# A change to a kernel

A Trainium2 kernel in Tile. Each change is traced through the code before it is run; then its result is given, and at the end why.

## The inputs

From the reference program:

~~~python
D_MODEL = 2048
BATCH = 1
SEQ = 256
DEPTH = 2
N_EVEN = (DEPTH + 1) // 2
N_ODD = DEPTH // 2
N_MEM = 256
ROPE_THETA = 500000.0
ROT_FRAC = 4
EPS = 1e-6
Q_BLOCK = 128
MLA_HEADS = 8
MLA_Q_RANK = 512
MLA_KV_RANK = 256
MLA_NOPE = 128
MLA_ROPE = 64
MLA_V = 128
MOBA_HEADS = 8
MOBA_DH = 128
MOBA_BLOCK = 256
MOBA_TOPK = 3
MOBA_QCHUNK = 32
SWA_HEADS = 16
SWA_KV_HEADS = 2
SWA_DH = 64
SWA_WINDOW = 128
DIL_HEADS = 6
DIL_DH = 128
DIL_PATTERNS = ((128, 1), (512, 4), (2048, 16))
MEM_HEADS = 4
MEM_DH = 128
MEMQ_W = MEM_HEADS * MEM_DH
EVEN_VW = MLA_HEADS * MLA_V + MOBA_HEADS * MOBA_DH + MEMQ_W
EVEN_SPLITS = (MLA_Q_RANK, MLA_KV_RANK, MLA_ROPE, 3 * MOBA_HEADS * MOBA_DH, MEMQ_W, EVEN_VW)
EVEN_IN = sum(EVEN_SPLITS)
ODD_VW = SWA_HEADS * SWA_DH + DIL_HEADS * DIL_DH + MEMQ_W
ODD_SPLITS = ((SWA_HEADS + 2 * SWA_KV_HEADS) * SWA_DH, 3 * DIL_HEADS * DIL_DH, MEMQ_W, ODD_VW)
ODD_IN = sum(ODD_SPLITS)
kernel_name = "hybrid_mla_moba_swa_dilated_memory"
def setup_inputs(seed: int = 0) -> dict:
    key = jax.random.key(seed)
    ks = jax.random.split(key, 20)
    def dense(k, shape):
        return jax.random.normal(k, shape, jnp.float32) * shape[-2] ** -0.5
    def gain(k, shape):
        return 1.0 + 0.02 * jax.random.normal(k, shape, jnp.float32)
    return {
        "x": jax.random.normal(ks[0], (BATCH, SEQ, D_MODEL), jnp.float32),
        "mem": jax.random.normal(ks[1], (BATCH, N_MEM, D_MODEL), jnp.float32),
        "ev_norm_g": gain(ks[2], (N_EVEN, D_MODEL)),
        "ev_w_in": dense(ks[3], (N_EVEN, D_MODEL, EVEN_IN)),
        "ev_q_norm_g": gain(ks[4], (N_EVEN, MLA_Q_RANK)),
        "ev_w_uq": dense(ks[5], (N_EVEN, MLA_Q_RANK, MLA_HEADS * (MLA_NOPE + MLA_ROPE))),
        "ev_kv_norm_g": gain(ks[6], (N_EVEN, MLA_KV_RANK)),
        "ev_w_ukv": dense(ks[7], (N_EVEN, MLA_KV_RANK, MLA_HEADS * (MLA_NOPE + MLA_V))),
        "ev_mem_norm_g": gain(ks[8], (N_EVEN, D_MODEL)),
        "ev_w_mem_kv": dense(ks[9], (N_EVEN, D_MODEL, 2 * MEMQ_W)),
        "ev_w_out": dense(ks[10], (N_EVEN, EVEN_VW, D_MODEL)),
        "od_norm_g": gain(ks[11], (N_ODD, D_MODEL)),
        "od_w_in": dense(ks[12], (N_ODD, D_MODEL, ODD_IN)),
        "od_sinks": 0.5 * jax.random.normal(ks[13], (N_ODD, SWA_HEADS), jnp.float32),
        "od_mem_norm_g": gain(ks[14], (N_ODD, D_MODEL)),
        "od_w_mem_kv": dense(ks[15], (N_ODD, D_MODEL, 2 * MEMQ_W)),
        "od_w_out": dense(ks[16], (N_ODD, ODD_VW, D_MODEL)),
        "final_norm_g": gain(ks[17], (D_MODEL,)),
    }
def setup_inputs(seed=0):
    import zlib
    import numpy as np
    out = dict(_drawn_inputs(seed))
    spreads = {}
    factors = {'ev_norm_g': 8.0,
     'ev_q_norm_g': 8.0,
     'ev_kv_norm_g': 8.0,
     'ev_mem_norm_g': 8.0,
     'od_norm_g': 8.0,
     'od_sinks': 180.256,
     'od_mem_norm_g': 8.0,
     'final_norm_g': 22.65}
    for name, (base, spread) in spreads.items():
        noise = np.random.default_rng([zlib.crc32(name.encode()), seed]).standard_normal(out[name].shape)
        drawn = base * np.exp(spread * noise) if base else spread * noise
        out[name] = __import__('jax').numpy.asarray(drawn.astype(out[name].dtype))
    for name, factor in factors.items():
        out[name] = (out[name] * factor).astype(out[name].dtype)
    return out
~~~

## The kernel

This version passes the check below. Parts that the changes do not touch are left out, as marked.

~~~python
from collections import deque
from contextlib import ExitStack
import numpy as np
import concourse.bass as bass
import concourse.tile as tile
from concourse import mybir
from concourse._compat import with_exitstack
F32 = mybir.dt.float32
F32R = mybir.dt.float32r
AF = mybir.ActivationFunctionType
OP = mybir.AluOpType
PSUM = bass.MemoryType.PSUM
DRAM = bass.MemoryType.DRAM
S = 256
D = 2048
EPS = 1e-6
NEG = -1e30
HB = 4
RB = 4
AHEAD = HB - 1
NQK = 7
NSPL = 4
# ... lines 23 to 28 stand in the diff
class Grp:
    def __init__(self, mat, cols, kt, rows=None):
        self.mat, self.cols, self.kt, self.rows = mat, cols, kt, rows
        self.nc = len(cols[0])
        cut = (kt + 2) // 4 * 2
        self.order = [(c, k) for ks in ((0, cut), (cut, kt)) for c in range(len(cols)) for k in range(*ks, 2)]
        self.sizes = [2 * self.nc] * len(self.order)
    def pack(self, mats):
        w = mats[self.mat] if self.rows is None else mats[self.mat][self.rows]
        w = [w[:, c].reshape(self.kt, 128, self.nc) for c in self.cols]
        return np.stack([w[c][k:k + 2].transpose(1, 0, 2) for c, k in self.order]).reshape(-1)
# ... lines 40 to 57 left out
    def add(name, mat, cols, kt=16, rows=None):
        p.append((name, Grp(mat, [np.concatenate(cols)], kt, rows)))
# ... lines 60 to 112 left out
C_LAY = 512
NLAY = 1408
MASK0, MASK1 = 1024, 512
G_EV, G_EVM, G_OD, G_ODM, G_Q, G_KV = 0, 16, 32, 48, 64, 68
def _consts():
# ... lines 118 to 126 left out
        return np.concatenate([a[h] for a in t for h in range(2)], axis=1)
# ... lines 128 to 134 left out
    def blocks(m):
        m = np.stack([m[0:128, 0:128], m[128:256, 0:128], m[128:256, 128:256]], 1)
        return m.reshape(128, 3, 32, 4).transpose(0, 3, 1, 2).reshape(128, 384)
    l0[:, MASK0:MASK0 + 384] = blocks(np.where(dist >= 0, f(0), f(NEG)))
    l1 = c[:, C_LAY + NLAY:]
    l1[:, 0:MASK1] = rope(16, 16, 8)
    l1[:, MASK1:MASK1 + 384] = blocks(np.where((dist >= 0) & (dist <= 127), f(0), f(NEG)))
    cnt = ((dist >= 0) & (dist <= 128)).astype(f) + ((dist >= 0) & (dist % 4 == 0)) \
        + ((dist >= 0) & (dist % 16 == 0))
# ... lines 144 to 153 stand in the diff
    small = ctx.enter_context(tc.tile_pool(name="small", bufs=1))
    ps = ctx.enter_context(tc.tile_pool(name="ps", bufs=1, space=PSUM))
    dram = ctx.enter_context(tc.tile_pool(name="dram", bufs=1, space=DRAM))
    ctx.enter_context(tc.manual_schedule())
    class Free:
        def __init__(self, name, n, shape, pool=None, dt=F32):
            self.name = name
            self.free = deque((pool or pers).tile(shape, dt, name=f"{name}{i}") for i in range(n))
            self.low = n
        def get(self):
            assert self.free, f"no {self.name} left"
            t = self.free.popleft()
            self.low = min(self.low, len(self.free))
            return t
        def put(self, t):
            self.free.append(t)
    pers.tile([128, LEAD], F32, name="lead")
    bufA = pers.tile([128, 18, 512], F32R, name="bufA")
    bufB = pers.tile([128, 20, 512], F32R, name="bufB")
    cst = small.tile([128, C_LAY], F32, name="cst")
    lay = small.tile([128, NLAY], F32, name="lay")
    gn = small.tile([128, 70], F32, name="gn")
    snk = small.tile([128, 2, 16], F32, name="snk")
    ones = small.tile([128, 128], F32, name="ones")
    hx = small.tile([128, 2], F32, name="hx")
    warm = small.tile([128, 2], F32, name="warm")
    mhalf = small.tile([128, 2], F32, name="mhalf")
    rm = small.tile([128, 2], F32, name="rm")
    kpe = [None, bufA[:, 16, :], bufA[:, 17, :]]
    kc = [None, bufB[:, 16, :]]
    vz = small.tile([128, 2, 128], F32, name="vz")
    vzr = bufB[:, 19, :].rearrange("p (a s c) -> p a s c", a=2, s=2)
    qk = Free("qk", NQK, [128, 256])
    big = Free("big", NLAND, [128, 1024])
    vr = Free("vr", 2, [128, 1024], dt=F32R)
    spl = Free("spl", NSPL, [128, 512], dt=F32R)
# ... lines 190 to 198 stand in the diff
    wds = Free("wd", 4, [256 * 512], dram)
    def wtile(tag, n=256, bufs=2):
        return (small if n < 256 else work).tile([128, n], F32, name=tag, tag=tag, bufs=bufs)
# ... lines 202 to 204 left out
    for name, g in plan:
# ... lines 206 to 232 left out
    X, XB = {}, {}
# ... lines 234 to 241 left out
    def issue(it):
        if it[0] in "we":
            i = it[1]
            n = sizes[i]
            t = wp.tile([128, 1024], F32, name="raw", tag="raw", bufs=RB)
            src = bass.AP(tensor=wall.tensor, offset=wall.offset + offs[i], ap=[[n, 128], [1, n]])
# ... lines 248 to 251 left out
        elif it[0] in "mq":
            t = big.get() if it in lent else wp.tile([128, 1024], F32, name="raw", tag="raw", bufs=RB)
            src = (memT, memT, xT)[it[1]] if it[0] == "m" else (xr, memr)[it[1]]
# ... lines 255 to 291 left out
    HALVES = slice(0, 512), slice(512, 1024)
    def mem_part(raw, dst, gc, kt, k):
# ... lines 294 to 300 stand in the diff
        hi, lo = (wp.tile([128, 1024], F32R, name=h, tag=h, bufs=HB) for h in ("hi", "lo"))
# ... lines 302 to 308 stand in the diff
                part(HALVES[k])
        done_with(stream[1], m)
# ... lines 311 to 313 left out
    def consume(it, late=False):
        if it[0] in "we":
            i = it[1]
            n = sizes[i]
            raw = raws.pop(it)
            if it[0] == "e":
                k = 4 * early.index(i)
                hi, lo = (bufB[:, r:r + 2, :].rearrange("p a b -> p (a b)") for r in (k, k + 2))
            else:
                hi, lo = (wp.tile([128, 1024], F32R, name=h, tag=h, bufs=HB) for h in ("hi", "lo"))
            cuts = HALVES if i == 1 else (slice(0, n),)
            for c in cuts:
                nc.scalar.activation(hi[:, c], raw[:, c], AF.Copy)
# ... lines 327 to 333 stand in the diff
                later.append(sub)
            else:
                sub()
        elif it[0] == "m":
            _, L, j = it
            raw = raws.pop(it)
            gc, dst = ((G_EVM, bufB), (G_ODM, bufA), (G_EV, bufA))[L]
            for k in range(4):
                mem_part(raw, dst, gc, 4 * j + k, k)
            done_with(it, raw)
        elif it[0] == "q":
            _, u, j = it
            raw = raws.pop(it)
            for t in range(2):
                rowsq(raw[:, 512 * t:512 * t + 512], (ss, ssm)[u][:, t, j:j + 1])
            nsq[u] += 1
            st8["inflight"] -= 1
    GF, nsq = [], [0, 0]
    def ensure(n, late=False):
        n = min(n, npieces)
        while n not in splits and st8["use"] < len(stream) and (n < npieces):
            it = stream[st8["use"]]
            consume(it, late and it == ("w", n))
# ... lines 357 to 363 stand in the diff
        ctl["heads"] += 1
        yield from g
        ctl["heads"] -= 1
    def g_call():
        ctl["meet"] = ctl["tick"] + 1
        yield
    def g_meet():
        for _ in range(WAIT):
            if ctl["meet"] == ctl["tick"]:
                return
            yield
    def run_bg():
        ctl["tick"] += 1
        ctl["gap"] += 1
# ... lines 378 to 388 stand in the diff
            mmring.popleft()["force"]()
        mmring.append({})
        return ps.tile([128, 512], F32, name="mm", tag="mm", bufs=4), mmring[-1]
    def g_evac(slots, evac):
        it = evac()
# ... lines 394 to 402 stand in the diff
        while left:
            try:
# ... lines 405 to 409 left out
    def step(halves):
        i = ctl["i"]
        ensure(i)
        done = []
        halves(*splits[i], 0, done)
        while later:
# ... lines 416 to 421 stand in the diff
        del splits[i]
# ... lines 423 to 428 stand in the diff
    def run(name, xv, evac):
        nm, g = plan[pos["g"]]
        assert nm == name, (nm, name)
        pos["g"] += 1
        cur = {}
        n = g.nc
        def piece(c, k0):
            def mm(hi, lo, half, done):
# ... lines 437 to 450 left out
                if kt == g.kt - 1:
                    (p0, s0), (p1, s1) = cur[c, 0], cur[c, 1]
                    e = evac[c] if isinstance(evac, list) else evac
                    done.append(g_evac([s0, s1], lambda: e([p0, p1])))
# ... lines 455 to 457 left out
    def split(src, dst):
        hi, lo = (dst[:, 0], dst[:, 1]) if len(dst.shape) == 3 else (dst[:, 0:256], dst[:, 256:512])
        if len(src.shape) == 3:
# ... lines 461 to 467 stand in the diff
            self.v = land["t"][:, 0:256 * n].rearrange("p (g s j) -> p s g j", g=8, s=n)[:, s]
        def drop(self):
            self.land["n"] -= 1
            if self.land["n"] == 0:
                big.put(self.land["t"])
    def rows_of(p, n):
        return p.rearrange("p (s i b) -> p b s i", s=n, b=4)
    def laid_out(W, n):
# ... lines 476 to 484 stand in the diff
            nc.scalar.activation(o, p, AF.Copy, scale=r[:, t:t + 1])
    def rope_rows(W, n, s0, s1, kind, t):
        tab, m, w, k = {"d": (cst, 8, 32, 128), "c": (lay, 4, 16, 128), "r": (lay, 8, 8, 256)}[kind]
        per = 32 // w
        if kind == "r":
            v = W[:, 0:128 * n].rearrange("p (b g h i) -> p b g h i", b=4, h=2, i=8)[:, :, 2 * s0:2 * s1]
            x1, x2 = v[:, :, :, 0], v[:, :, :, 1]
            g = 2 * (s1 - s0)
        else:
            v = W[:, 0:128 * n].rearrange("p (b g i) -> p b g i", b=4, i=w)[:, :, per * s0:per * s1, 0:m]
            g = per * (s1 - s0)
        cs, sn = (tab[:, 2 * k * i + k * t:2 * k * i + k * t + k].rearrange("p (b g i) -> p b g i", b=4, i=m)
# ... lines 497 to 503 stand in the diff
            mul(A, x1, cs)
# ... lines 505 to 518 stand in the diff
                rope_rows(Ws[t], n, *k, t)
            yield
        while L is None and not big.free:
            yield
# ... lines 523 to 529 stand in the diff
        nc.sync.dma_start(d[0:256 * w].rearrange("(t p f) -> p t f", t=2, p=128),
                          L[:, 0:2 * w].rearrange("p (t f) -> p t f", t=2))
        for _ in range(5):
            yield
        nc.sync.dma_start(L[:, 0:2 * w].rearrange("p (g f) -> p g f", g=8),
                          d[0:256 * w].rearrange("(g p f) -> p g f", g=8, p=128))
        wds.put(d)
        for _ in range(6):
            yield
        land = {"t": L, "n": n}
        done([Part(land, s, n) for s in range(n)])
    def rows(kinds, done, r=None):
        n = len(kinds)
        n0 = n - kinds.count("g")
        ropes = [(kinds.index(k), kinds.rindex(k) + 1, k) for k in "dcr" if k in kinds]
        def evac(cur):
            Ws = []
            while len(wide.free) < 2:
                yield
            for t in range(2):
                Ws.append(wide.get())
# ... lines 551 to 576 stand in the diff
        yield
        yield from g_rstd(acc, col, n)
    def scaled_split(t, gcol, dst):
        g = gn[:, gcol:gcol + 1]
# ... lines 581 to 592 stand in the diff
            yield
        while len(wide.free) < 2:
            yield
        Ws = [wide.get(), wide.get()]
        for t in range(2):
            copy(laid_out(Ws[t], 4), rows_of(x[:, 512 * t:512 * t + 512], 4), None, t)
            yield
        yield from g_land(Ws, 4, [], XT.append, x)
    def g_split_x(dst, flag):
        for j in range(4):
            while len(XT) <= j:
                yield
            for k in range(4):
                t, kt = XT[j][k], 4 * j + k
                yield from scaled_split(t.v, G_OD + kt, dst[:, kt, :])
                t.drop()
                flag.append(kt)
    Y, SG, OT = {}, {}, {}
    def put_y(kt, y):
        dst, done = Y["buf"][:, kt, :], Y["done"]
        yield from split(y, dst)
        done.add(kt)
    def g_finish(kt, po):
# ... lines 616 to 622 stand in the diff
            yield
            yield from put_y(kt, y)
        else:
            t = osg.get()
            nc.scalar.activation(t, po[:, 0:256], AF.Copy)
            banks.put(po)
            OT[kt] = t
    def g_gate(kt, sg):
# ... lines 631 to 637 stand in the diff
            yield
            yield from put_y(kt, y)
        else:
            SG[kt] = sg
    def gates(kts, parts):
        for i, (kt, p) in enumerate(zip(kts, parts)):
            launch(after(i, g_gate(kt, p)))
    def cuts3(P):
        return [(c, laid_out(P, 3)[:, :, s]) for c, s in ((slice(0, 128), slice(0, 1)), (slice(128, 384), slice(1, 3)))]
# ... lines 647 to 663 stand in the diff
            nc.scalar.activation(P, rows_of(sc[:, c], 2) if mask is None else P, AF.Exp, bias=s[:, 2 + t:3 + t], scale=scale,
                                 accum_out=s[:, 4 + t:5 + t])
        if sink is not None:
# ... lines 667 to 677 stand in the diff
        nc.sync.dma_start(c.rearrange("(p f) -> p f", p=128), P[:, 0:128 * n])
        for _ in range(4):
            yield
        nc.sync.dma_start(P[:, 0:128 * n].rearrange("p (a f) -> p a f", a=4),
                          c.rearrange("(a p f) -> p a f", a=4, p=128))
        pds.put(d)
        for _ in range(5):
            yield
    def g_causal_T(P, r, out):
        while not pw.free:
            yield
# ... lines 689 to 698 stand in the diff
        hi, lo = PT[:, 0:256], PT[:, 256:512]
        p = P.rearrange("p (a s j) -> p s a j", a=4, s=3)
        parts = [v.rearrange("p (s a j) -> p s a j", a=4, s=2) for v in (hi, lo)]
# ... lines 702 to 708 stand in the diff
        gs = []
        for t in range(2):
            while not pw.free:
                yield
            w = pw.get()
# ... lines 714 to 720 stand in the diff
            next(gs[t])
# ... lines 722 to 726 left out
        while not (ptp.free and spl.free):
            yield
        hi, lo = ptp.get(), spl.get()
        p = [P[t][:, 0:256].rearrange("p (a s j) -> p s a j", a=4, s=2) for t in range(2)]
        parts = [v.rearrange("p (s t a j) -> p t s a j", t=2, s=2, a=4) for v in (hi, lo)]
        out.append((hi, lo))
        for t in range(2):
# ... lines 734 to 740 stand in the diff
        while len(spl.free) < len(raws) or len(qf.free) < len(plain):
            yield
        gs = []
        for t in plain:
            f = qf.get()
            out.append(f)
            nc.scalar.activation(f.rearrange("p (g j) -> p g j", j=32), t.v[:, 0:4], AF.Copy)
        for t, r, c in raws:
            u = spl.get()
# ... lines 750 to 767 left out
    def pv_causal(po, v, T, st=True, sp=True):
        pv3(po[:, 0:256], v[0:2], T[0:2], st, False)
        nc.tensor.matmul(po[:, 128:256], v[2], T[2], start=False, stop=sp, skip_group_check=True)
    class Val:
        def __init__(self, n, mem=False, u=None):
            self.n, self.ready, self.given, self.mem = n, True, u is not None, mem
            self.us = [u] if self.given else []
# ... lines 775 to 795 left out
    def g_causal(kt, raws, pe, V, vo, mask, scale, free):
        R = []
        yield from g_split([(t, r, (128, 0, 128)[i]) for i, (t, r) in enumerate(raws)], R, [t for t, r in raws[0::2]])
# ... lines 799 to 801 left out
        b, P = banks.get(), pp.get()
# ... lines 803 to 816 left out
        T = []
# ... lines 818 to 832 left out
    def g_swa(j, q, kc, scale):
        B, T, R = [], [], []
# ... lines 835 to 840 left out
        P = [pp.get() for s in range(2)]
# ... lines 842 to 877 left out
    def g_mem(kt, q, k, V, vo):
        while not V.ready:
            yield
        R = []
# ... lines 882 to 886 left out
        b, P = banks.get(), [pp.get(), pp.get()]
# ... lines 888 to 892 left out
        T = []
# ... lines 894 to 911 left out
    def after(n, g):
        for _ in range(n):
            yield
        yield from g
    def v_evac(V, c0=0, n=512, r=None):
        def evac(cur):
            yield from V.take()
            src = [p[:, c0:c0 + n] for p in cur]
            hi, lo = (v[:, 0:n] for v in V.parts[0])
            for o, t in ((hi, 0), (V.second[:, 0:n], 1)):
                if r is None:
                    nc.scalar.activation(o, src[t], AF.Copy)
                else:
# ... lines 925 to 933 stand in the diff
        for t in range(2):
            nc.scalar.activation(V.parts[t][0], src[t], AF.Copy, scale=rm[:, t:t + 1])
# ... lines 936 to 949 stand in the diff
    for i in range(2):
# ... lines 951 to 954 left out
        return lambda kt: buf[:, kt, :]
# ... lines 956 to 961 stand in the diff
    ss = small.tile([128, 2, 5], F32, name="ss")
    ssm = small.tile([128, 2, 4], F32, name="ssm")
    rx = small.tile([128, 2], F32, name="rx")
    rc = small.tile([128, 2, 2], F32, name="rc")
# ... lines 966 to 972 stand in the diff
        rflag.append(1)
    def g_m0():
        yield from g_rows(1, ssm, D, rm)
# ... lines 976 to 978 left out
        while len(wide.free) < 2:
            yield
        Ws = [wide.get(), wide.get()]
# ... lines 982 to 985 left out
        V = Val(4, True)
# ... lines 987 to 996 left out
    def g_mems(V0=None):
        while len(KM) < 4 or len(QM) < 4 or (V0 is None and len(VM) < 3):
            yield
        V = V0 or VM[2]
# ... lines 1001 to 1018 left out
    def c_evac(i, n, gc, kt):
# ... lines 1020 to 1022 left out
        def c_split(parts):
# ... lines 1024 to 1026 left out
            for k in range(0, m + 2, 2):
                for g in gs[max(k - 2, 0):k + 2]:
                    next(g, None)
                for p in parts[max(k - 2, 0):k]:
# ... lines 1031 to 1034 left out
        def evac(cur):
            s = wtile("st", 8, 16)
            for t in range(2):
                nc.scalar.activation(wtile("e", 512, 2)[:, 0:n], cur[t][:, 0:n], AF.Square, scale=rx[:, t:t + 1],
                                     accum_out=s[:, t:t + 1])
# ... lines 1040 to 1046 stand in the diff
                    yield
                Ws.append(wide.get())
                o = laid_out(Ws[t], m + i)
                copy(o[:, :, 0:m], rows_of(cur[t][:, 0:n], m), R, t, t == 1)
                if i:
                    src = cur[t][:, n:n + 64].rearrange("p (i b) -> p b i", b=4)
                    for h in range(2):
                        copy(o[:, :, m, 16 * h:16 * h + 16], src, rx, t)
                yield
            launch(g_land(Ws, m + i, [(m, m + 1, "r")] if i else [], landed))
# ... lines 1057 to 1082 left out
        while g not in KN or not QR:
# ... lines 1084 to 1091 left out
    for g in range(2):
        V = Val(4, u=None if g else bufB[:, 14:16, :].rearrange("p a b -> p (a b)"))
# ... lines 1094 to 1109 left out
    for g in range(2):
        V = Val(4)
        run(f"bv{g}", xv(bufA), v_evac(V, r=rx))
        for i in range(2):
            run(f"bqk{g}{i}", xv(bufA), rows("dddd", lambda p, h=4 * g + 2 * i, V=V: kq_done(h, V, p), rx))
    for g in range(2):
        run(f"gC{g}", xv(bufA), rows("gggg", lambda p, g=g: gates(range(8 + 4 * g, 12 + 4 * g), p)))
    def yv(order):
        buf, done = Y["buf"], Y["done"]
# ... lines 1119 to 1124 stand in the diff
    def wo_evac(xi, j):
# ... lines 1126 to 1132 stand in the diff
            if xi == 1:
                nc.sync.dma_start(x1d[j], XB[xi, j])
# ... lines 1135 to 1139 left out
    def final_gain(o, x, j):
        for h in range(2):
            c = slice(256 * h, 256 * h + 256)
            nc.gpsimd.tensor_tensor(o[:, c], x[:, c], GF[2 * j + h], op=OP.mult)
    XT = []
    run("wo00", yv(KORD0), [wo_evac(1, j) for j in range(2)])
# ... lines 1146 to 1152 stand in the diff
        yield
        yield
        yield from g_rstd(ss, rx, D)
        half(rx)
        yield from g_split_x(bufB, x1flag)
    launch(g_x1())
    KM, QM = [], []
    Y["buf"], Y["done"] = bufA, set()
    YM = 14
    run("mk1", xv(bufA), rows("pppp", KM.extend, rm))
    V = Val(4, True)
    run("mv1", xv(bufA), lambda cur: vm_split(V, cur))
    launch(g_mems(V))
# ... lines 1166 to 1180 stand in the diff
        queue.append(g_swa(j, t, kc, 64.0 ** -0.5))
    def dil(h, k, q):
        queue.append(g_causal(8 + h, [(q, ALL), (k, ALL)], None, V0 if h < 3 else V1, 128 * (h % 3),
                              lay[:, MASK1 + 384:MASK1 + 768], 128.0 ** -0.5, [q, k]))
    def g_kc(p):
        t = kc[0] = qk.get()[:, 0:128]
        yield from split(p.v, kc[1])
        nc.scalar.activation(t.rearrange("p (g j) -> p g j", j=32), p.v[:, 0:4], AF.Copy)
        p.drop()
    def p0(p):
# ... lines 1191 to 1209 left out
    for name, kinds, done in (("p0", "cccc", p0), ("p1", "gggg", lambda p: gates(range(14, 18), p)),
# ... lines 1211 to 1214 left out
                              ("p9", "ggg", lambda p: gates(range(11, 14), p))):
        run(name, xv(bufB), rows(kinds, done, rx) if kinds else v_evac(V1, 0, 384, rx))
# ... lines 1217 to 1223 stand in the diff
            yield
        x = X[2, 3][:, t, :]
        s = wtile("st", 8, 16)
# ... lines 1227 to 1262 stand in the diff
    y1 = yv(KORD1)
    n = len(plan[-1][1].sizes)
    for t in range(2):
        p, slot = mmtile()
        slot["force"] = lambda: None
        for i in range(n):
            ensure(npieces - n + i)
            hi, lo = splits[npieces - n + i]
            for h in range(2):
# ... lines 1272 to 1276 left out
                nc.tensor.matmul(p, xh, lo[:, w], start=False, stop=False, skip_group_check=True)
                nc.tensor.matmul(p, xl, hi[:, w], start=False, stop=i + h == n, skip_group_check=True)
                while later:
# ... lines 1280 to 1284 left out
            launch(g_last(0, p, 2))
    while active:
# ... lines 1287 to 1292 stand in the diff
    return np.ascontiguousarray(a.reshape(2, 128, 4, 512).transpose(2, 1, 0, 3).reshape(4, 128, 1024))
def kernel(**inputs):
    import concourse.bacc as _bacc
    from concourse.bass_utils import run_bass_kernel_spmd as _run
    a = {k: np.asarray(v) for k, v in inputs.items()}
    mats = {k: a[k][0] for k in ("ev_w_in", "ev_w_uq", "ev_w_ukv", "ev_w_mem_kv", "ev_w_out",
                                 "od_w_in", "od_w_mem_kv", "od_w_out")}
    wall = np.concatenate([g.pack(mats) for _, g in _plan()])
# ... lines 1301 to 1322 left out
~~~

## The check

Each version is built for the chip and then run in the instruction-level simulator with its race detector on. The run must end, and the outputs must be finite and agree with the reference within bounds. A version can fail by a data race, a semaphore race, a deadlock, NaN or inf, wrong values, a read of memory that it has not written, or a refusal by the build. The simulator fills memory that was never written with NaN and refuses most reads of bytes that still belong to an earlier tile. Tile gives a tile its slot at its first write; tiles of one tag take their slots in the order in which the code first writes them, while other ready work may be reordered; a deadlock over slots is found when the kernel is built. The race detector takes semaphore waits and drains, with what follows from them, as order. Queue order serves between TensorE's matmuls and transposes, except in the row-tile case below; on another engine it does not order a compute instruction's write after an earlier compute instruction's read, whatever the distance. It also counts as data races, when nothing orders them, two engines on one PSUM bank and 32-partition quadrant, reads included; two matmuls from different row tiles of one tiling mode into one bank and quadrant; and two Pool instructions in which different Q7 cores both read or both write the same 16 partitions, the cores being counted from each operand's start partition. A wait on an engine's compute instruction covers its earlier compute instructions. Most reads of SBUF or PSUM bytes last written under another tensor's name are refused, padding included.

## Change 1, to the kernel above

~~~diff
--- before.py
+++ after.py
@@ -23,6 +23,7 @@
 XIN, XSQ, MSQ = 9, 16, 24
 LEAD = 32
 WAIT = 10
+SHARE, SAVED = 800, 800
 NLAND = 8
 def _cols(start, n=128):
     return np.arange(start, start + n)
@@ -144,10 +145,20 @@
     ln = np.log(np.maximum(cnt, 1.0).astype(np.float64)) * np.sqrt(128.0)
     l1[:, MASK1 + 384:MASK1 + 768] = blocks(np.where(cnt > 0, ln, NEG).astype(f))
     return c
+class Meter:
+    def __init__(self, engine):
+        self.engine, self.spent = engine, 0
+    def __getattr__(self, name):
+        f = getattr(self.engine, name)
+        def call(out, *a, **k):
+            self.spent += 100 + int(np.prod(out.shape[1:]))
+            return f(out, *a, **k)
+        return call
 @with_exitstack
 def body(ctx, tc, xr, xT, memT, memr, wall, gains, fing, sinks, consts, out):
     nc = tc.nc
     plan = _plan()
+    vec = Meter(nc.vector)
     pers = ctx.enter_context(tc.tile_pool(name="pers", bufs=1))
     wp = ctx.enter_context(tc.tile_pool(name="wp", bufs=1))
     work = ctx.enter_context(tc.tile_pool(name="work", bufs=1))
@@ -190,9 +201,10 @@
     osg = qk
     pp = Free("P", 8, [128, 384], work)
     ptp = Free("PT", 3, [128, 512], work, F32R)
-    banks = Free("at", 4, [128, 512], ps)
+    banks = Free("at", 3, [128, 512], ps)
     x1d = dram.tile([4, 128, 1024], F32, name="x1d")
     pw = Free("W", 1, [128, 384], work)
+    pw.put(ps.tile([128, 512], F32, name="W1"))
     wide = Free("wide", 2, [128, 512], work)
     qf = Free("qf", 4, [128, 128], work)
     pds = Free("pd", 8, [128 * 384], dram)
@@ -294,7 +306,7 @@
         m = raw[:, 256 * k:256 * (k + 1)]
         g = gn[:, gc + kt:gc + kt + 1]
         nc.scalar.activation(dst[:, kt, 0:256], m, AF.Copy, scale=g)
-        nc.vector.scalar_tensor_tensor(dst[:, kt, 256:512], m, g, dst[:, kt, 0:256].bitcast(F32),
+        vec.scalar_tensor_tensor(dst[:, kt, 256:512], m, g, dst[:, kt, 0:256].bitcast(F32),
                                        op0=OP.mult, op1=OP.subtract)
     def consume_first():
         w, m = raws.pop(stream[0]), raws.pop(stream[1])
@@ -302,7 +314,7 @@
         splits[0] = (hi, lo)
         def part(c):
             nc.scalar.activation(hi[:, c], w[:, c], AF.Copy)
-            nc.vector.tensor_tensor(lo[:, c], w[:, c], hi[:, c].bitcast(F32), op=OP.subtract)
+            vec.tensor_tensor(lo[:, c], w[:, c], hi[:, c].bitcast(F32), op=OP.subtract)
         for k in range(4):
             mem_part(m, bufB, G_EVM, k, k)
             if k < 2:
@@ -327,7 +339,7 @@
             splits[i] = (hi, lo)
             def sub():
                 for c in cuts:
-                    nc.vector.tensor_tensor(lo[:, c], raw[:, c], hi[:, c].bitcast(F32), op=OP.subtract)
+                    vec.tensor_tensor(lo[:, c], raw[:, c], hi[:, c].bitcast(F32), op=OP.subtract)
                 st8["inflight"] -= 1
                 dma_ahead()
             if late:
@@ -357,7 +369,8 @@
             st8["use"] += 1
             dma_ahead()
     active, queue = [], deque()
-    ctl = {"i": 0, "gap": 0, "pace": 4, "max": 6, "heads": 0, "tick": 0, "meet": -1}
+    ctl = {"i": 0, "gap": 0, "pace": 4, "max": 6, "heads": 0, "tick": 0, "meet": -1, "share": 0}
+    urgent = set()
     def launch(g):
         active.append(g)
     def head(g):
@@ -378,11 +391,17 @@
         if queue and ctl["heads"] < ctl["max"] and ctl["gap"] >= ctl["pace"]:
             active.append(head(queue.popleft()))
             ctl["gap"] = 0
+        ctl["share"] = min(ctl["share"] + SHARE, SAVED)
         for g in list(active):
+            if ctl["share"] < 0 and g not in urgent:
+                continue
+            spent = vec.spent
             try:
                 next(g)
             except StopIteration:
                 active.remove(g)
+                urgent.discard(g)
+            ctl["share"] -= vec.spent - spent
     mmring = deque()
     def mmtile():
         if len(mmring) == 4:
@@ -394,9 +413,20 @@
         left = [1]
         def force():
             if left:
+                print('FORCE', plan[pos['g']-1][0], ctl['tick'])
                 left.clear()
+                n_ = 0
                 for _ in it:
-                    pass
+                    n_ += 1
+                    if n_ > 1000:
+                        print("pos", pos, plan[pos["g"]-1][0], "heads", ctl["heads"], "queue", len(queue), [(f.name, len(f.free)) for f in (banks, pp, ptp, spl, vr, big, qk)], [getattr(g, "gi_frame", None) and g.gi_code.co_name for g in active])
+                        for g in active:
+                            f=g
+                            st=[]
+                            while f is not None and hasattr(f,'gi_frame') and f.gi_frame:
+                                st.append((f.gi_code.co_name,f.gi_frame.f_lineno)); f=f.gi_yieldfrom
+                            print(st)
+                        raise SystemExit
         for r in slots:
             r["force"] = force
         yield
@@ -416,6 +446,7 @@
             later.pop(0)()
         for g in done:
             launch(g)
+            urgent.add(g)
         run_bg()
         done = []
         halves(*splits[i], 1, done)
@@ -423,6 +454,7 @@
         ensure(i + AHEAD, True)
         for g in done:
             launch(g)
+            urgent.add(g)
         run_bg()
         ctl["i"] = i + 1
     pos = {"g": 0}
@@ -461,7 +493,7 @@
             hi, lo = (v.rearrange("p (g j) -> p g j", j=32) for v in (hi, lo))
         nc.scalar.activation(hi, src, AF.Copy)
         yield
-        nc.vector.tensor_tensor(lo, src, hi.bitcast(F32), op=OP.subtract)
+        vec.tensor_tensor(lo, src, hi.bitcast(F32), op=OP.subtract)
     class Part:
         def __init__(self, land, s, n):
             self.land = land
@@ -476,9 +508,9 @@
         return W[:, 0:128 * n].rearrange("p (b s i) -> p b s i", b=4, s=n)
     def copy(o, p, r, t, vector=False):
         if vector and r is None:
-            nc.vector.tensor_copy(o, p)
+            vec.tensor_copy(o, p)
         elif vector:
-            nc.vector.tensor_scalar(o, p, r[:, t:t + 1], None, op0=OP.mult)
+            vec.tensor_scalar(o, p, r[:, t:t + 1], None, op0=OP.mult)
         elif r is None:
             nc.scalar.activation(o, p, AF.Copy)
         else:
@@ -497,7 +529,7 @@
                   [:, :, 0:g] for i in range(2))
         e = wtile("e", 512, 2)
         A, B = (e[:, 256 * i:256 * i + 4 * g * m].rearrange("p (b g i) -> p b g i", b=4, i=m) for i in range(2))
-        mul, add = (lambda o, a, b: nc.vector.tensor_tensor(o, a, b, op=OP.mult)), OP.add
+        mul, add = (lambda o, a, b: nc.gpsimd.tensor_tensor(o, a, b, op=OP.mult)), OP.add
         if kind == "r":
             e = wtile("e", 512, 2)
             C, E = (e[:, 256 * i:256 * i + 4 * g * m].rearrange("p (b g i) -> p b g i", b=4, i=m) for i in range(2))
@@ -505,14 +537,14 @@
             mul(B, x2, sn)
             mul(C, x2, cs)
             mul(E, x1, sn)
-            nc.vector.tensor_tensor(x1, A, B, op=OP.subtract)
-            nc.vector.tensor_tensor(x2, C, E, op=OP.add)
+            nc.gpsimd.tensor_tensor(x1, A, B, op=OP.subtract)
+            nc.gpsimd.tensor_tensor(x2, C, E, op=OP.add)
         else:
             lo, hi = slice(0, m // 2), slice(m // 2, m)
             mul(A, v, cs)
             mul(B[:, :, :, lo], v[:, :, :, hi], sn[:, :, :, lo])
             mul(B[:, :, :, hi], v[:, :, :, lo], sn[:, :, :, hi])
-            nc.vector.tensor_tensor(v, A, B, op=OP.add)
+            nc.gpsimd.tensor_tensor(v, A, B, op=OP.add)
     def g_land(Ws, n, ropes, done, L=None):
         for k in ropes:
             for t in range(2):
@@ -523,7 +555,7 @@
         L = L or big.get()
         w = 128 * n
         for t in range(2):
-            nc.vector.transpose(L[:, w * t:w * t + w], Ws[t][:, 0:w])
+            vec.transpose(L[:, w * t:w * t + w], Ws[t][:, 0:w])
             wide.put(Ws[t])
         yield
         d = wds.get()
@@ -551,26 +583,26 @@
                 o = laid_out(Ws[t], n)
                 src = rows_of(cur[t][:, 0:128 * n], n)
                 if n0:
-                    copy(o[:, :, 0:n0], src[:, :, 0:n0], r, t, t == 1)
+                    copy(o[:, :, 0:n0], src[:, :, 0:n0], r, t)
                 if n0 < n:
                     nc.scalar.activation(o[:, :, n0:n], src[:, :, n0:n], AF.Tanh, scale=hx[:, t:t + 1])
             yield
             if n0 < n:
                 for t in range(2):
                     o, src = laid_out(Ws[t], n), rows_of(cur[t][:, 0:128 * n], n)
-                    nc.vector.tensor_scalar(o[:, :, n0:n], o[:, :, n0:n], 1.0, hx[:, t:t + 1], op0=OP.add, op1=OP.mult)
-                    nc.vector.tensor_tensor(o[:, :, n0:n], o[:, :, n0:n], src[:, :, n0:n], op=OP.mult)
+                    vec.tensor_scalar(o[:, :, n0:n], o[:, :, n0:n], 1.0, hx[:, t:t + 1], op0=OP.add, op1=OP.mult)
+                    vec.tensor_tensor(o[:, :, n0:n], o[:, :, n0:n], src[:, :, n0:n], op=OP.mult)
                 yield
             launch(g_land(Ws, n, ropes, done))
         return evac
     def rsqrt(s, n, r, w=2):
-        nc.vector.tensor_scalar(s[:, 0:w], s[:, 0:w], 1.0 / n, EPS, op0=OP.mult, op1=OP.add)
+        vec.tensor_scalar(s[:, 0:w], s[:, 0:w], 1.0 / n, EPS, op0=OP.mult, op1=OP.add)
         nc.gpsimd.tensor_tensor(s[:, 2:2 + w], s[:, 0:w], mhalf[:, 0:w], op=OP.pow)
         yield
-        nc.vector.tensor_tensor(s[:, 4:4 + w], s[:, 2:2 + w], s[:, 2:2 + w], op=OP.mult)
-        nc.vector.tensor_tensor(s[:, 4:4 + w], s[:, 4:4 + w], s[:, 0:w], op=OP.mult)
-        nc.vector.tensor_scalar(s[:, 4:4 + w], s[:, 4:4 + w], -0.5, 1.5, op0=OP.mult, op1=OP.add)
-        nc.vector.tensor_tensor(r, s[:, 4:4 + w], s[:, 2:2 + w], op=OP.mult)
+        vec.tensor_tensor(s[:, 4:4 + w], s[:, 2:2 + w], s[:, 2:2 + w], op=OP.mult)
+        vec.tensor_tensor(s[:, 4:4 + w], s[:, 4:4 + w], s[:, 0:w], op=OP.mult)
+        vec.tensor_scalar(s[:, 4:4 + w], s[:, 4:4 + w], -0.5, 1.5, op0=OP.mult, op1=OP.add)
+        vec.tensor_tensor(r, s[:, 4:4 + w], s[:, 2:2 + w], op=OP.mult)
     def g_rows(u, acc, n, col):
         while nsq[u] < 4:
             yield
@@ -581,12 +613,12 @@
         hi, lo = (v.rearrange("p (g j) -> p g j", j=32) for v in (dst[:, 0:256], dst[:, 256:512]))
         nc.scalar.activation(hi, t, AF.Copy, scale=g)
         yield
-        nc.vector.scalar_tensor_tensor(lo, t, g, hi.bitcast(F32), op0=OP.mult, op1=OP.subtract)
+        vec.scalar_tensor_tensor(lo, t, g, hi.bitcast(F32), op0=OP.mult, op1=OP.subtract)
     def rowsq(src, acc):
         nc.scalar.activation(wtile("e", 512, 2), src, AF.Square, accum_out=acc)
     def g_rstd(ss, r, n):
         s = wtile("st", 8, 16)
-        nc.vector.tensor_reduce(s[:, 0:2], ss[:, :, 0:4], axis=mybir.AxisListType.X, op=OP.add)
+        vec.tensor_reduce(s[:, 0:2], ss[:, :, 0:4], axis=mybir.AxisListType.X, op=OP.add)
         yield from rsqrt(s, n, r)
     def g_turn_x(x):
         for _ in range(4):
@@ -616,7 +648,7 @@
         if kt in SG:
             sg = SG.pop(kt)
             y = wtile("y", bufs=2)
-            nc.vector.tensor_tensor(y.rearrange("p (g j) -> p g j", j=32),
+            vec.tensor_tensor(y.rearrange("p (g j) -> p g j", j=32),
                                     po[:, 0:256].rearrange("p (g j) -> p g j", j=32), sg.v, op=OP.mult)
             sg.drop()
             banks.put(po)
@@ -631,7 +663,7 @@
         if kt in OT:
             o = OT.pop(kt)
             y = wtile("y", bufs=2)
-            nc.vector.tensor_tensor(y.rearrange("p (g j) -> p g j", j=32),
+            nc.gpsimd.tensor_tensor(y.rearrange("p (g j) -> p g j", j=32),
                                     o.rearrange("p (g j) -> p g j", j=32), sg.v, op=OP.mult)
             osg.put(o)
             sg.drop()
@@ -647,17 +679,17 @@
     def g_softmax(sc, mask, scale, sink, Ps):
         s = wtile("st", 8, 16)
         if mask is None:
-            nc.vector.tensor_reduce(s[:, 0:2], sc.rearrange("p (t k) -> p t k", t=2),
+            vec.tensor_reduce(s[:, 0:2], sc.rearrange("p (t k) -> p t k", t=2),
                                     axis=mybir.AxisListType.X, op=OP.max)
         else:
             for t, (c, P) in enumerate(Ps):
                 n = P.shape[2]
-                nc.vector.tensor_tensor_reduce(P, rows_of(sc[:, c], n), laid_out(mask, 3)[:, :, t:t + n], 1.0, -3.0e38,
+                vec.tensor_tensor_reduce(P, rows_of(sc[:, c], n), laid_out(mask, 3)[:, :, t:t + n], 1.0, -3.0e38,
                                                OP.add, OP.max, s[:, t:t + 1])
         if sink is None:
-            nc.vector.tensor_scalar(s[:, 2:4], s[:, 0:2], -scale, None, op0=OP.mult)
+            vec.tensor_scalar(s[:, 2:4], s[:, 0:2], -scale, None, op0=OP.mult)
         else:
-            nc.vector.tensor_scalar(s[:, 2:4], s[:, 0:2], -scale, snk[:, 1, sink:sink + 1],
+            vec.tensor_scalar(s[:, 2:4], s[:, 0:2], -scale, snk[:, 1, sink:sink + 1],
                                     op0=OP.mult, op1=OP.min)
         yield
         for t, (c, P) in enumerate(Ps):
@@ -667,11 +699,11 @@
             nc.scalar.activation(s[:, 6:8], s[:, 2:4], AF.Exp, bias=snk[:, 0, sink:sink + 1])
         yield
         if sink is not None:
-            nc.vector.tensor_tensor(s[:, 4:6], s[:, 4:6], s[:, 6:8], op=OP.add)
-        nc.vector.reciprocal(s[:, 6:8], s[:, 4:6])
+            vec.tensor_tensor(s[:, 4:6], s[:, 4:6], s[:, 6:8], op=OP.add)
+        vec.reciprocal(s[:, 6:8], s[:, 4:6])
         yield s[:, 6:8]
     def g_turn(P, W, n):
-        nc.vector.transpose(P[:, 0:128 * n], W)
+        vec.transpose(P[:, 0:128 * n], W)
         yield
         d = pds.get()
         c = d[0:128 * 128 * n]
@@ -689,10 +721,10 @@
         w = pw.get()
         (_, p0), (_, p1) = cuts3(P)
         nc.scalar.activation(laid_out(w, 3)[:, :, 1:3], p1, AF.Copy, scale=r[:, 1:2])
-        nc.vector.tensor_scalar(laid_out(w, 3)[:, :, 0:1], p0, r[:, 0:1], None, op0=OP.mult)
+        vec.tensor_scalar(laid_out(w, 3)[:, :, 0:1], p0, r[:, 0:1], None, op0=OP.mult)
         yield
         pw.put(w)
-        yield from g_turn(P, w, 3)
+        yield from g_turn(P, w[:, 0:384], 3)
         while not ptp.free:
             yield
         PT = ptp.get()
@@ -702,7 +734,7 @@
         out.append((hi, lo, p[:, 2], PT))
         nc.scalar.activation(parts[0], p[:, 0:2], AF.Copy)
         yield
-        nc.vector.tensor_tensor(parts[1], p[:, 0:2], parts[0].bitcast(F32), op=OP.subtract)
+        vec.tensor_tensor(parts[1], p[:, 0:2], parts[0].bitcast(F32), op=OP.subtract)
         yield
         yield
     def g_mem_T(P, r, out):
@@ -714,7 +746,7 @@
             if t:
                 nc.scalar.activation(w[:, 0:256], P[t][:, 0:256], AF.Copy, scale=r[:, 1:2])
             else:
-                nc.vector.tensor_scalar(w[:, 0:256], P[t][:, 0:256], r[:, 0:1], None, op0=OP.mult)
+                vec.tensor_scalar(w[:, 0:256], P[t][:, 0:256], r[:, 0:1], None, op0=OP.mult)
             yield
             pw.put(w)
             gs.append(g_turn(P[t], w[:, 0:256], 2))
@@ -734,7 +766,7 @@
             nc.scalar.activation(parts[0][:, t], p[t], AF.Copy)
         yield
         for t in range(2):
-            nc.vector.tensor_tensor(parts[1][:, t], p[t], parts[0][:, t].bitcast(F32), op=OP.subtract)
+            vec.tensor_tensor(parts[1][:, t], p[t], parts[0][:, t].bitcast(F32), op=OP.subtract)
         yield
         yield
     def g_split(raws, out, plain=()):
@@ -925,9 +957,9 @@
                     nc.scalar.activation(o, src[t], AF.Copy, scale=r[:, t:t + 1])
             yield
             if r is None:
-                nc.vector.tensor_tensor(lo, src[0], hi.bitcast(F32), op=OP.subtract)
+                vec.tensor_tensor(lo, src[0], hi.bitcast(F32), op=OP.subtract)
             else:
-                nc.vector.scalar_tensor_tensor(lo, src[0], r[:, 0:1], hi.bitcast(F32), op0=OP.mult, op1=OP.subtract)
+                vec.scalar_tensor_tensor(lo, src[0], r[:, 0:1], hi.bitcast(F32), op0=OP.mult, op1=OP.subtract)
         return evac
     def vm_split(V, src):
         yield from V.take()
@@ -936,14 +968,14 @@
         yield
         for t in range(2):
             hi, lo = V.parts[t]
-            nc.vector.scalar_tensor_tensor(lo, src[t], rm[:, t:t + 1], hi.bitcast(F32), op0=OP.mult, op1=OP.subtract)
-    nc.vector.memset(ones, 1.0)
+            vec.scalar_tensor_tensor(lo, src[t], rm[:, t:t + 1], hi.bitcast(F32), op0=OP.mult, op1=OP.subtract)
+    vec.memset(ones, 1.0)
     nc.scalar.dma_start(gn, gains)
     w = spl.free[0][:, 0:128]
-    nc.vector.memset(w.bitcast(F32), 1.0)
+    vec.memset(w.bitcast(F32), 1.0)
     for i in range(10):
         a = ones if i < 7 else w
-        nc.tensor.matmul(banks.free[3][:, 0:128], a, a, start=True, stop=True)
+        nc.tensor.matmul(banks.free[2][:, 0:128], a, a, start=True, stop=True)
     nc.scalar.activation(warm, ones[:, 0:2], AF.Exp)
     nc.gpsimd.memset(mhalf, -0.5)
     nc.gpsimd.memset(vz, 0.0)
@@ -956,6 +988,7 @@
     def nv(buf, flag):
         def x(kt):
             while kt not in flag:
+                print('NVWAIT', kt, ctl['tick'])
                 run_bg()
             return buf[:, kt, :]
         return x
@@ -966,7 +999,7 @@
     KM, QM, VM = [], [], []
     rflag, mflag = [], []
     def half(r):
-        nc.vector.tensor_scalar(hx, r, 0.5, None, op0=OP.mult)
+        vec.tensor_scalar(hx, r, 0.5, None, op0=OP.mult)
     def g_r0():
         yield from g_rows(0, ss, D, rx)
         half(rx)
@@ -1040,7 +1073,7 @@
             yield
             R = rc[:, i]
             yield from rsqrt(s, n, R)
-            nc.vector.tensor_tensor(R, R, rx, op=OP.mult)
+            vec.tensor_tensor(R, R, rx, op=OP.mult)
             Ws = []
             for t in range(2):
                 while not wide.free:
@@ -1119,6 +1152,7 @@
         def x(k):
             kt = order[k]
             while kt not in done:
+                print('YVWAIT', kt, ctl['tick'], plan[pos['g']-1][0])
                 run_bg()
             return buf[:, kt, :]
         return x
@@ -1126,7 +1160,7 @@
         def evac(cur):
             x = X[xi, j]
             for t in range(2):
-                nc.vector.tensor_tensor(x[:, t, :], cur[t], x[:, t, :], op=OP.add)
+                vec.tensor_tensor(x[:, t, :], cur[t], x[:, t, :], op=OP.add)
             yield
             for t in range(2):
                 rowsq(x[:, t, :], ss[:, t, j:j + 1])
@@ -1146,7 +1180,7 @@
     for j in (2, 3):
         run(f"wo0{j}", yv(KORD0), wo_evac(1, j))
     qk.put(kpe[0])
-    nc.vector.tensor_scalar(snk[:, 1, :], snk[:, 0, :], -1.0, None, op0=OP.mult)
+    vec.tensor_scalar(snk[:, 1, :], snk[:, 0, :], -1.0, None, op0=OP.mult)
     nc.sync.dma_start(lay, consts[:, C_LAY + NLAY:C_LAY + 2 * NLAY])
     x1flag = []
     def g_x1():
@@ -1166,15 +1200,15 @@
     run("qm1", nv(bufB, x1flag), rows("pppp", QM.extend, rx))
     V0 = Val(3, u=bufB[:, 17:19, :].rearrange("p a b -> p (a b)"))
     v0_evac = v_evac(V0, 128, 384, rx)
-    nc.vector.tensor_scalar(bufB[:, 19, :], cst[:, 0:512], 0.0, None, op0=OP.mult)
+    vec.tensor_scalar(bufB[:, 19, :], cst[:, 0:512], 0.0, None, op0=OP.mult)
     def v1a_evac(cur):
         yield from v0_evac(cur)
         r0, r1 = rx[:, 0:1], rx[:, 1:2]
         for s in range(2):
             c = slice(64 * s, 64 * s + 64)
-            nc.vector.tensor_scalar(vz[:, s, c], cur[1][:, c], r1, None, op0=OP.mult)
-            nc.vector.tensor_scalar(vzr[:, 0, s, c], cur[0][:, c], r0, None, op0=OP.mult)
-            nc.vector.scalar_tensor_tensor(vzr[:, 1, s, c], cur[0][:, c], r0, vzr[:, 0, s, c].bitcast(F32),
+            vec.tensor_scalar(vz[:, s, c], cur[1][:, c], r1, None, op0=OP.mult)
+            vec.tensor_scalar(vzr[:, 0, s, c], cur[0][:, c], r0, None, op0=OP.mult)
+            vec.scalar_tensor_tensor(vzr[:, 1, s, c], cur[0][:, c], r0, vzr[:, 0, s, c].bitcast(F32),
                                            op0=OP.mult, op1=OP.subtract)
     run("v1a", xv(bufB), v1a_evac)
     def swa(j, t):
@@ -1217,7 +1251,7 @@
     run("wo10", yv(KORD1), [wo_evac(2, j) for j in range(2)])
     run("wo12", yv(KORD1), wo_evac(2, 2))
     eps = mhalf[:, 0:1]
-    nc.vector.memset(eps, EPS)
+    vec.memset(eps, EPS)
     nc.scalar.activation(warm, ones[:, 0:2], AF.Sqrt)
     def g_last(t, p, lag):
         for _ in range(lag):
@@ -1227,36 +1261,36 @@
         q, q1 = pp.get()[:, 0:256], pp.get()[:, 0:256]
         lo, hi = slice(0, 256), slice(256, 512)
         for c in (lo, hi):
-            nc.vector.tensor_tensor(x[:, c], p[:, c], x[:, c], op=OP.add)
+            vec.tensor_tensor(x[:, c], p[:, c], x[:, c], op=OP.add)
         nc.scalar.activation(q, x[:, lo], AF.Square, accum_out=ss[:, t, 3:4])
-        nc.vector.tensor_tensor_reduce(q1, x[:, hi], x[:, hi], 1.0, 0.0, OP.mult, OP.add, ss[:, t, 4:5])
-        nc.vector.tensor_reduce(s[:, 0:1], ss[:, t, :], axis=mybir.AxisListType.X, op=OP.add)
+        vec.tensor_tensor_reduce(q1, x[:, hi], x[:, hi], 1.0, 0.0, OP.mult, OP.add, ss[:, t, 4:5])
+        vec.tensor_reduce(s[:, 0:1], ss[:, t, :], axis=mybir.AxisListType.X, op=OP.add)
         yield
         a, b, u, v = s[:, 0:1], s[:, 1:2], s[:, 2:3], s[:, 3:4]
         nc.scalar.activation(b, a, AF.Sqrt, bias=eps, scale=1.0 / D)
-        nc.vector.tensor_scalar(v, a, 1.0 / D, EPS, op0=OP.mult, op1=OP.add)
-        yield
-        nc.vector.reciprocal(b, b)
-        nc.vector.scalar_tensor_tensor(u, b, v, b, op0=OP.mult, op1=OP.mult)
-        nc.vector.tensor_scalar(u, u, -0.5, 1.5, op0=OP.mult, op1=OP.add)
+        vec.tensor_scalar(v, a, 1.0 / D, EPS, op0=OP.mult, op1=OP.add)
+        yield
+        vec.reciprocal(b, b)
+        vec.scalar_tensor_tensor(u, b, v, b, op0=OP.mult, op1=OP.mult)
+        vec.tensor_scalar(u, u, -0.5, 1.5, op0=OP.mult, op1=OP.add)
         r = rx[:, t:t + 1]
-        nc.vector.tensor_tensor(r, u, b, op=OP.mult)
+        vec.tensor_tensor(r, u, b, op=OP.mult)
         yield
         def leave(j, c, e):
             o = X[2, j][:, t, c]
             if j == 3:
                 for h in range(c.start // 256, c.stop // 256):
                     k = slice(256 * h, 256 * h + 256)
-                    nc.vector.scalar_tensor_tensor(x[:, k], x[:, k], r, GF[6 + h], op0=OP.mult, op1=OP.mult)
+                    vec.scalar_tensor_tensor(x[:, k], x[:, k], r, GF[6 + h], op0=OP.mult, op1=OP.mult)
             elif e is nc.scalar:
                 nc.scalar.activation(o, o, AF.Copy, scale=r)
             else:
-                nc.vector.tensor_scalar(o, o, r, None, op0=OP.mult)
-            (nc.sync if e is nc.vector else nc.scalar).dma_start(
+                vec.tensor_scalar(o, o, r, None, op0=OP.mult)
+            (nc.sync if e is vec else nc.scalar).dma_start(
                 out[j][:, 512 * t + c.start:512 * t + c.stop], o)
         full = slice(0, 512)
-        for j, c, e in ((0, lo, nc.vector), (0, hi, nc.vector), (1, full, nc.scalar), (3, full, nc.vector),
-                        (2, lo, nc.scalar), (2, hi, nc.vector)):
+        for j, c, e in ((0, lo, vec), (0, hi, vec), (1, full, nc.scalar), (3, full, vec),
+                        (2, lo, nc.scalar), (2, hi, vec)):
             leave(j, c, e)
             if lag:
                 yield
@@ -1287,6 +1321,7 @@
         run_bg()
     for _ in g_last(1, p, 0):
         pass
+    print('LOW', [(f.name, f.low) for f in (qk, big, vr, spl, pp, pw, wide, qf, ptp, pds, wds, banks)])
 def _t_layout(a):
     return np.ascontiguousarray(a.T.reshape(4, 4, 128, S).transpose(0, 2, 1, 3).reshape(4, 128, 4 * S))
 def _row_layout(a):
~~~

### Trace

1. Hunks in order.
- `SHARE, SAVED = 800, 800`; class `Meter`; `vec = Meter(nc.vector)`: build-time counters.
- `banks` goes from 4 to 3 PSUM tiles; `pw` gains PSUM tile `W1` [128, 512].
- `mem_part`, `consume_first`, `sub`: `nc.vector` renamed `vec`.
- `ctl["share"]`, `urgent`; `run_bg` skips generators; `force` gains prints and an exit; `step` marks evacuations urgent.
- `split`, `copy`: rename.
- `rope_rows`: all `tensor_tensor` move to GpSimd (`W`, tag `e`, `cst`, `lay`).
- `g_land`: rename. `rows`: the `t == 1` copy moves to ScalarE.
- `rsqrt` to `g_finish`: rename. `g_gate`: multiply moves to GpSimd (`y`, `o`, `sg.v`).
- `g_softmax`, `g_turn`, `g_mem_T`, `v_evac`, `vm_split`: rename. `g_causal_T` passes `w[:, 0:384]`.
- Warm-up matmul uses `banks.free[2]`.
- The rest: prints, renames, `e is vec` in `leave`.

2. `Meter`. `call(out, *a, **k)` needs the output as first positional argument. Every `vec.` call gives it so, `memset(ones, 1.0)` and `transpose(P[...], W)` included. In `leave`, `e is nc.scalar` is false for `vec` and `e is vec` picks `nc.sync`, so the queues are unchanged.

3. PSUM space: `mm` 4 banks, `at` 3, `W1` one (512 fp32 = 2 KiB): 8 of 8. `banks.free[2]` is the last of three.

4. `W1` as an operand. `pw.free` starts as [W0, W1]; `get` pops left and `put` appends, so users alternate SBUF, PSUM. Writers are ScalarE and VectorE with fp32 outputs, allowed in PSUM; no GpSimd or DMA names `w`, since `g_turn` DMAs only `P`. Two engines on one bank: in `g_causal_T` ScalarE writes `s = 1:3` and VectorE writes `s = 0:1` of the same bank. The Trainium skill (PSUM — Partial Sum Buffer) calls that a collision even at disjoint columns unless guarded; Tile serialises same-bank pairs of two engines within a tensor, and `W1` is one tensor alone in its bank. That closes the race.

5. Shapes. `laid_out(w, 3)` slices `W[:, 0:384]`: b=4, s=3, i=32, all 384 columns written. `g_turn(P, w[:, 0:384], 3)` reads those 384; columns 384:512 are never read. `g_mem_T` writes and reads `w[:, 0:256]`. Other users of `pw` may lie in `g_swa`, lines 842 to 877, left out. `vec.transpose` now has a PSUM source, one input only; the Trainium skill's DMA page lists the DVE transpose as SBUF → SBUF, while its PSUM page lets VectorE read PSUM.

6. GpSimd operands. `rope_rows` works on `Ws` from `wide` (pool `work`), `e` from `wtile`, and `cst`/`lay`: SBUF, fp32. `g_gate` reads `o` from `osg = qk` and `sg.v` from `big`: SBUF. The twin in `g_finish` reads PSUM `po` and stays on `vec`. All operands start at partition 0 and span 128, so each Q7 core keeps its own 16 partitions. Kind "r" takes two `e` tiles with `bufs=2` and no yield between them, so the slots suffice. `v` is [p, b, g, i], three free dims. `x1`, `x2` are overwritten after all four multiplies read them; that write-after-read on one engine rests on Tile's tracked dependencies. No fault.

7. `rows`: `copy(..., r, t)` falls to ScalarE with `scale=r[:, t:t+1]` or a plain Copy; it reads `cur[1]` in PSUM, legal. Values equal up to rounding.

8. The skip changes trace order, and Tile derives dependencies from trace order, so every hand-over between generators needs a look. `share` rises to at most 800 a tick. One `vec.transpose` of 512 columns costs 612, so a `g_land` step with n=4 costs 1224: 800 becomes -424, the remaining non-urgent generators are skipped, and the next tick starts at 376. A larger debt, for example -1100, gives -300 at the next tick, and all non-urgent generators skip it. The share recovers, so loops on `run_bg` end.

9. Does a skip fall between `pw.put(w)` and the transpose? In `g_causal_T`:
`pw.put(w)` then `yield from g_turn(P, w[:, 0:384], 3)`, whose first line is the transpose. No yield lies between, so the read is traced before another generator can take `w`. In `g_mem_T`: `pw.put(w)`, `gs.append(g_turn(...))`, `next(gs[t])` in the same step, for t=0 and t=1. Closed. `g_land` puts `Ws[t]` right after its transpose; `wds.put(d)` and `pds.put(d)` follow the read-back DMA.

10. Early flags. `put_y` adds `kt` to `done` after `split` finishes; `g_split_x` appends after `scaled_split`; `g_kc` sets `kc[0]` first, then `split` yields before `kc[1]` is complete and before `t` is written. Its reader `g_swa` (lines 835 to 877) is left out; it enters through `queue`, is launched later, and sits later in `active`. Since `share` only falls within a tick, a skipped earlier generator means all later non-urgent ones are skipped, so a later generator never overtakes an earlier one. The earlier ones can run further ahead.

11. Urgent evacuations and the main stream do overtake non-urgent generators. Before `g_last`, `rx` is written by `g_r0` and `g_x1`, non-urgent. In `g_x1`, `g_rstd(ss, rx, D)` and `half(rx)` precede `g_split_x`, and `qm1` waits on `x1flag` through `nv`, so layer-1 readers of `rx` come after the new value. The following `xv(bufB)` runs come after `qm1` has waited for all 16 `kt`. `rm` comes from `g_m0`, long before `mk1`.

12. Buffer reuse without a flag. `mk1` reads `bufA` as memory data while `Y["buf"] = bufA` takes later `put_y` writes; `g_mems(V)` needs `QM`, which follows `mk1` and `mv1`, and the gates come later still. `wo0*` waits on every `kt` through `yv`, so all layer-0 heads have finished before `lay` is reloaded and before `qk.put(kpe[0])`. Ropes precede heads, so the old `lay` tables are done too.

13. `force`. It drains `it` with no `run_bg`. `rows.evac` spins on `while len(wide.free) < 2: yield`; `wide` has two tiles, held until the non-urgent `g_land` runs its transposes. With a delayed `g_land`, a forced evacuation would spin 1000 times and raise `SystemExit`, stopping the build. Timing: the ring has 4 slots, a group of one column block takes 2, so among such groups group g+2 forces group g. A group with kt=16 has 8 pieces and 16 ticks, so about 16 ticks lie between launch and force. `g_land` needs up to four rope steps (now free of `vec` cost) plus one transpose step, and a free `big`. A margin exists; shorter groups (lines 1094 to 1109, left out) have less. `v_evac` waits in `V.take()` on at most one `vr` tile, freed by heads that now share 3 banks, and on a free `big` tile; this wait is the thinnest, and the plan that decides it is not printed.

14. `Free.get` asserts on empty lists. `banks.get()` callers' guards (799 to 801, 835 to 840, 882 to 886) are left out; `g_swa` appears to hold two. `g_last` takes four `pp` tiles of eight unguarded, after `yv(KORD1)` has seen all heads finish.

15. Weighing. No printed line gives a certain fault. The riskiest new access is `W1`, written by two engines and transposed from PSUM; the bank pairing is serialised by Tile, and `w[:, 0:384]` keeps the read within written columns. Possible failures, in order: a refusal of the PSUM transpose or a spin in `force` at build, then an overtaken hand-over in unprinted lines. The forecast is a pass.

Verdict before the run: it passes the check (chance of passing: 62 in 100).

### Result

The version deadlocked.

~~~text
DeadlockException: Deadlock detected!
Tile y_2872 (needed by I-2873, InstTensorTensor from kernel.py::155) is waiting for a slot of tag 'y' (without tag= or offset=, a tile's tag is its name) of pool 'work' (bufs=2); all of that tag's slots are held by y_2842, y_2870.
Tile raw_2895 (needed by I-2896, InstDMACopy from kernel.py::263) is waiting for a slot of tag 'raw' (without tag= or offset=, a tile's tag is its name) of pool 'wp' (bufs=4); all of that tag's slots are held by raw_2766, raw_2792, raw_2825, raw_2867.
If the tiles on a line above must be live at the same time, raise bufs= for their tag or give some of them another tag.
  line 1353, in kernel: with tile.TileContext(nc) as tc:
~~~

## Trying a fix

The first line of the message says that `y_2872`, first written by I-2873 in `Meter.call`, needs one of two slots that `y_2842` and `y_2870` hold. The only printed metered writer of tag `y` is the multiply in `g_finish`; `g_gate` writes `y` on GpSimd. Each `y` lives over three steps: multiply, `hi`, then the `lo` subtraction in `split`. No printed line counts these lives. The new skip, likely the trigger, stops later generators while earlier ones advance, so a third multiply can enter VectorE's order before a holder's subtraction. The second line, `raw_2895` against four `raw` tiles, is likely a consequence: `lo` subtractions queue behind I-2873. A repair must admit two lives only; a count in both writers needs no SBUF, unlike more `bufs`.

~~~diff
--- before.py
+++ after.py
@@ -370,5 +370,5 @@
             dma_ahead()
     active, queue = [], deque()
-    ctl = {"i": 0, "gap": 0, "pace": 4, "max": 6, "heads": 0, "tick": 0, "meet": -1, "share": 0}
+    ctl = {"i": 0, "gap": 0, "pace": 4, "max": 6, "heads": 0, "tick": 0, "meet": -1, "share": 0, "y": 0}
     urgent = set()
     def launch(g):
@@ -648,4 +648,7 @@
         if kt in SG:
             sg = SG.pop(kt)
+            while ctl["y"] == 2:
+                yield
+            ctl["y"] += 1
             y = wtile("y", bufs=2)
             vec.tensor_tensor(y.rearrange("p (g j) -> p g j", j=32),
@@ -655,4 +658,5 @@
             yield
             yield from put_y(kt, y)
+            ctl["y"] -= 1
         else:
             t = osg.get()
@@ -663,4 +667,7 @@
         if kt in OT:
             o = OT.pop(kt)
+            while ctl["y"] == 2:
+                yield
+            ctl["y"] += 1
             y = wtile("y", bufs=2)
             nc.gpsimd.tensor_tensor(y.rearrange("p (g j) -> p g j", j=32),
@@ -670,4 +677,5 @@
             yield
             yield from put_y(kt, y)
+            ctl["y"] -= 1
         else:
             SG[kt] = sg
~~~

A third `y` is now written only after an earlier one's subtraction has been traced, so its slot comes free without later work. The holders need only ticks, and `share` recovers, so the waits end. A waiting generator keeps `po`, or `o`, and `sg` longer; with three banks this may delay heads and leave a forced evacuation spinning. The PSUM transpose from `W1` may also show a fault that the deadlock hid. Passing remains likelier than not. Chance of passing: 73 in 100.

The patched version passed the check.

The run confirms that two holders of `y` at a time suffice for the check; the patched version was not run on a chip. The patch cures the fault: a third multiply is written only after a holder's subtraction. It gives up letting that multiply go ahead at once, so `po` or `o`, and `sg`, are held longer. A cap of two lives is not the only possible repair: the message also offers more `bufs` or another tag, and neither was tried. That the skip set it off was not tested alone. `st` in `g_softmax` likewise lives across yields; `ctl["heads"] < ctl["max"]` caps the heads taken from `queue`, but how many `st` tiles a head holds stands in left-out lines.

## Why change 1 failed

The deciding rule is Tile's: a tile gets its slot at its first write, tiles of one tag are first written in code order, and a slot comes free only after its holder's last use. A last use that stands behind the waiting write in the same engine's order therefore cannot free it. Here `tc.manual_schedule()` keeps each engine's instructions in the order in which the code writes them.

The earlier kernel has the same `wtile` lines. The callers of `g_finish` and the generators that held `y_2842` and `y_2870` are not printed; in the printed lines only timing protected them: every generator advanced each tick, `gates` staggered by `after(i, ...)`, and heads started `pace` apart.

On a chip. The build stops while the instructions are being ordered, so no program exists and nothing reaches a chip.

The trace in hindsight. Step 8 said "every hand-over between generators needs a look", but steps 9 to 14 visited `Free` lists, flags, shared tiles such as `rx`, `bufA` and `lay`, and `force`, and, the `mm` ring apart, no tagged tile held across a `yield`. Step 6 counted slots for `e` ("no yield between them, so the slots suffice") and listed `g_gate`'s inputs, yet passed over `y = wtile("y", bufs=2)` directly above the multiply. Step 10 ended with "The earlier ones can run further ahead" and did not follow it up.

One multiply costs 100 + 256 = 356, so a share of 800 admits three in a tick (444, 88, then -268), and `g_gate`'s multiply on GpSimd costs none.

The counts in steps 3 and 8 recount correctly, as do, for groups of one column block, the ring and tick counts in step 13. Its "up to four rope steps" is too many: `g_land` yields once per entry of `ropes`, after both values of `t`, and `rows` makes at most three entries. The risks ranked in step 15 did not occur. The patched version keeps `W1` and its transpose, which settles build and simulator only. The failing version reached scheduling without a spin in `force`.

To carry over. When a change alters how trace-time generators are interleaved or skipped, list every tagged tile held across a `yield` and check that, once `bufs` tiles are held, the next first write does not come ahead of the last use that must free its slot. A cap in the code on the simultaneous holders, as in the patch, is one way to make sure of it.
